# Splitting the attention-branch output hand-over into two halves, moving its tanh scratch buffer, and reordering the delta-rule preparation turns

A Trainium2 kernel in raw Bass, reviewed for correctness before it was run.

## The reference

~~~python
import math
import jax
import jax.numpy as jnp
from jax import lax
import numpy as np
D_MODEL = 2048
BATCH = 1
SEQ = 256
DEPTH = 2
CHUNK = 64
GDN_HEADS = 8
GDN_HEAD_DIM = 128
GDN_WIDTH = GDN_HEADS * GDN_HEAD_DIM
GDN_CONV = 4
CONV_WIDTH = 1024
CONV_KERNEL = 31
ATT_HEADS = 8
ATT_KV_HEADS = 2
ATT_HEAD_DIM = 128
ATT_WIDTH = ATT_HEADS * ATT_HEAD_DIM
ATT_KV_WIDTH = ATT_KV_HEADS * ATT_HEAD_DIM
IDX_HEADS = 8
IDX_HEAD_DIM = 64
TOPK_MAX = 256
QBLOCK = 128
REL_BUCKETS = 32
REL_MAX_DIST = 128
N_BRANCH = 3
EPS = 1e-6
IN_SPLITS = (3 * GDN_WIDTH, GDN_WIDTH, GDN_HEADS, GDN_HEADS, 2 * CONV_WIDTH, CONV_WIDTH,
             ATT_WIDTH, ATT_KV_WIDTH, ATT_KV_WIDTH, ATT_WIDTH, IDX_HEADS * IDX_HEAD_DIM,
             IDX_HEAD_DIM, IDX_HEADS, N_BRANCH * D_MODEL)
N_IN = sum(IN_SPLITS)
kernel_name = 'hybrid_gdn_conformer_dsa_trunk'
def rms_norm(x, g):
    xf = x.astype(jnp.float32)
    y = xf * lax.rsqrt(jnp.mean(xf * xf, axis=-1, keepdims=True) + EPS)
    return (y * g.astype(jnp.float32)).astype(x.dtype)
def layer_norm(x, g, b):
    xf = x.astype(jnp.float32)
    mu = jnp.mean(xf, axis=-1, keepdims=True)
    var = jnp.mean(jnp.square(xf - mu), axis=-1, keepdims=True)
    y = (xf - mu) * lax.rsqrt(var + EPS)
    return (y * g.astype(jnp.float32) + b.astype(jnp.float32)).astype(x.dtype)
def l2_norm(x):
    xf = x.astype(jnp.float32)
    return xf * lax.rsqrt(jnp.sum(xf * xf, axis=-1, keepdims=True) + EPS)
def causal_depthwise_conv(x, w):
    k = w.shape[0]
    return lax.conv_general_dilated(
        x, w[:, None, :].astype(x.dtype), window_strides=(1,), padding=[(k - 1, 0)],
        dimension_numbers=('NWC', 'WIO', 'NWC'), feature_group_count=x.shape[-1])
def split_columns(p):
    outs = []
    start = 0
    for size in IN_SPLITS:
        outs.append(p[..., start:start + size])
        start += size
    return outs
def t5_bucket(rel):
    nb = REL_BUCKETS // 2
    max_exact = nb // 2
    offset = jnp.where(rel > 0, nb, 0)
    n = jnp.abs(rel)
    nf = jnp.maximum(n, 1).astype(jnp.float32)
    large = max_exact + (jnp.log(nf / max_exact) / math.log(REL_MAX_DIST / max_exact)
                         * (nb - max_exact)).astype(jnp.int32)
    large = jnp.minimum(large, nb - 1)
    return offset + jnp.where(n < max_exact, n, large)
def gated_delta_rule(q, k, v, g, beta):
    bsz, seq, nh, dk = q.shape
    dv = v.shape[-1]
    nc = seq // CHUNK
    f32 = jnp.float32
    def chunks(t):
        return t.astype(f32).reshape(bsz, nc, CHUNK, nh, -1).transpose(0, 1, 3, 2, 4)
    qc = chunks(q) * (dk ** -0.5)
    kc = chunks(k)
    vc = chunks(v)
    gc = jnp.cumsum(chunks(g[..., None])[..., 0], axis=-1)
    bc = chunks(beta[..., None])
    pos = jnp.arange(CHUNK)
    incl = pos[:, None] >= pos[None, :]
    strict = pos[:, None] > pos[None, :]
    decay = jnp.exp(jnp.where(incl, gc[..., :, None] - gc[..., None, :], -jnp.inf))
    kb = kc * bc
    a_strict = jnp.where(strict, jnp.einsum('bnhid,bnhjd->bnhij', kb, kc) * decay, 0.0)
    eye = jnp.eye(CHUNK, dtype=f32)
    t_inv = lax.linalg.triangular_solve(eye + a_strict, jnp.broadcast_to(eye, a_strict.shape),
                                        left_side=True, lower=True)
    u = t_inv @ (vc * bc)
    w = t_inv @ (kb * jnp.exp(gc)[..., None])
    intra = jnp.where(incl, jnp.einsum('bnhid,bnhjd->bnhij', qc, kc) * decay, 0.0)
    def step(state, inp):
        q_i, k_i, u_i, w_i, g_i, a_i = inp
        v_new = u_i - w_i @ state
        o_i = (q_i * jnp.exp(g_i)[..., None]) @ state + a_i @ v_new
        g_last = g_i[..., -1]
        k_dec = k_i * jnp.exp(g_last[..., None] - g_i)[..., None]
        state = state * jnp.exp(g_last)[..., None, None] + jnp.einsum('bhcd,bhce->bhde', k_dec, v_new)
        return state, o_i
    xs = tuple(jnp.moveaxis(t, 1, 0) for t in (qc, kc, u, w, gc, intra))
    s0 = jnp.zeros((bsz, nh, dk, dv), f32)
    _, o = lax.scan(step, s0, xs)
    return o.transpose(1, 0, 3, 2, 4).reshape(bsz, seq, nh, dv).astype(v.dtype)
def dsa_sparse_attention(q, k, v, q_idx, k_idx, w_idx, rel_bias):
    bsz, seq = q.shape[:2]
    topk = min(TOPK_MAX, seq // 4)
    nblk = seq // QBLOCK
    grp = ATT_HEADS // ATT_KV_HEADS
    key_pos = jnp.arange(seq)
    f32 = jnp.float32
    k_idx_f = k_idx.astype(f32)
    def block(i):
        start = i * QBLOCK
        qb = lax.dynamic_slice_in_dim(q, start, QBLOCK, axis=1)
        qib = lax.dynamic_slice_in_dim(q_idx, start, QBLOCK, axis=1).astype(f32)
        wib = lax.dynamic_slice_in_dim(w_idx, start, QBLOCK, axis=1).astype(f32)
        qpos = start + jnp.arange(QBLOCK)
        s_idx = jnp.einsum('bqhd,bsd->bqhs', qib, k_idx_f) * (IDX_HEAD_DIM ** -0.5)
        score = jnp.einsum('bqh,bqhs->bqs', wib * (IDX_HEADS ** -0.5), jax.nn.relu(s_idx))
        admissible = (key_pos[None, :] // CHUNK) <= (qpos[:, None] // CHUNK)
        score = jnp.where(admissible[None], score, -jnp.inf)
        _, sel = lax.top_k(score, topk)
        valid = (sel // CHUNK) <= (qpos[None, :, None] // CHUNK)
        kg = jax.vmap(lambda kk, ii: kk[ii])(k, sel).astype(f32)
        vg = jax.vmap(lambda vv, ii: vv[ii])(v, sel).astype(f32)
        qg = qb.reshape(bsz, QBLOCK, ATT_KV_HEADS, grp, ATT_HEAD_DIM).astype(f32)
        logits = jnp.einsum('bqhgd,bqnhd->bqhgn', qg, kg) * (ATT_HEAD_DIM ** -0.5)
        bias = rel_bias[t5_bucket(sel - qpos[None, :, None])].astype(f32)
        bias = bias.reshape(bsz, QBLOCK, topk, ATT_KV_HEADS, grp).transpose(0, 1, 3, 4, 2)
        logits = jnp.where(valid[:, :, None, None, :], logits + bias, -jnp.inf)
        p = jax.nn.softmax(logits, axis=-1)
        o = jnp.einsum('bqhgn,bqnhd->bqhgd', p, vg)
        return o.reshape(bsz, QBLOCK, ATT_WIDTH).astype(q.dtype)
    out = lax.map(block, jnp.arange(nblk))
    return out.transpose(1, 0, 2, 3).reshape(bsz, seq, ATT_WIDTH)
def setup_inputs(seed: int = 0) -> dict:
    key = jax.random.key(seed)
    ks = jax.random.split(key, 24)
    d = D_MODEL
    def nrm(k, shape, scale):
        return jax.random.normal(k, shape, jnp.float32) * scale
    return {
        'x': nrm(ks[0], (BATCH, SEQ, d), 1.0),
        'c': nrm(ks[1], (BATCH, d), 1.0),
        'rel_bias': nrm(ks[2], (REL_BUCKETS, ATT_HEADS), 0.5),
        'w_ada': nrm(ks[3], (DEPTH, d, 3 * d), 0.5 * d ** -0.5),
        'b_ada': nrm(ks[4], (DEPTH, 3 * d), 0.02),
        'norm_g': 1.0 + nrm(ks[5], (DEPTH, d), 0.02),
        'w_in': nrm(ks[6], (DEPTH, d, N_IN), d ** -0.5),
        'b_gate': nrm(ks[7], (DEPTH, N_BRANCH * d), 0.02),
        'conv_a_w': nrm(ks[8], (DEPTH, GDN_CONV, 3 * GDN_WIDTH), GDN_CONV ** -0.5),
        'a_log': jnp.log(jax.random.uniform(ks[9], (DEPTH, GDN_HEADS), jnp.float32, 1.0, 16.0)),
        'dt_bias': -4.0 + nrm(ks[10], (DEPTH, GDN_HEADS), 0.5),
        'gdn_norm_g': 1.0 + nrm(ks[11], (DEPTH, GDN_HEAD_DIM), 0.02),
        'w_proj_a': nrm(ks[12], (DEPTH, GDN_WIDTH, d), GDN_WIDTH ** -0.5),
        'conv_b_w': nrm(ks[13], (DEPTH, CONV_KERNEL, CONV_WIDTH), CONV_KERNEL ** -0.5),
        'conv_b_b': nrm(ks[14], (DEPTH, CONV_WIDTH), 0.02),
        'ln_b_g': 1.0 + nrm(ks[15], (DEPTH, CONV_WIDTH), 0.02),
        'ln_b_b': nrm(ks[16], (DEPTH, CONV_WIDTH), 0.02),
        'w_proj_b': nrm(ks[17], (DEPTH, CONV_WIDTH, d), CONV_WIDTH ** -0.5),
        'q_norm_g': 1.0 + nrm(ks[18], (DEPTH, ATT_HEAD_DIM), 0.02),
        'k_norm_g': 1.0 + nrm(ks[19], (DEPTH, ATT_HEAD_DIM), 0.02),
        'w_proj_c': nrm(ks[20], (DEPTH, ATT_WIDTH, d), ATT_WIDTH ** -0.5),
        'w_out': nrm(ks[21], (DEPTH, d, d), d ** -0.5),
    }
def reference(x, c, rel_bias, w_ada, b_ada, norm_g, w_in, b_gate, conv_a_w, a_log, dt_bias,
              gdn_norm_g, w_proj_a, conv_b_w, conv_b_b, ln_b_g, ln_b_b, w_proj_b, q_norm_g,
              k_norm_g, w_proj_c, w_out):
    bsz, seq, _ = x.shape
    f32 = jnp.float32
    cond = jax.nn.silu(c)
    for layer in range(DEPTH):
        shift, scale, gate = jnp.split((cond @ w_ada[layer] + b_ada[layer])[:, None, :], 3, axis=-1)
        h = rms_norm(x, norm_g[layer]) * (1.0 + scale) + shift
        (qkv_a, z_a, beta_raw, alpha_raw, glu_in, z_b, q_c, k_c, v_c, z_c,
         q_i, k_i, w_i, gate_raw) = split_columns(h @ w_in[layer])
        qkv_a = jax.nn.silu(causal_depthwise_conv(qkv_a, conv_a_w[layer]))
        q_a, k_a, v_a = (t.reshape(bsz, seq, GDN_HEADS, GDN_HEAD_DIM) for t in jnp.split(qkv_a, 3, axis=-1))
        beta = jax.nn.sigmoid(beta_raw.astype(f32))
        g = -jnp.exp(a_log[layer].astype(f32)) * jax.nn.softplus(alpha_raw.astype(f32) + dt_bias[layer])
        o_a = gated_delta_rule(l2_norm(q_a), l2_norm(k_a), v_a, g, beta)
        y_a = rms_norm(o_a, gdn_norm_g[layer]).reshape(bsz, seq, GDN_WIDTH) * jax.nn.silu(z_a)
        a_half, b_half = jnp.split(glu_in, 2, axis=-1)
        u = causal_depthwise_conv(a_half * jax.nn.sigmoid(b_half), conv_b_w[layer]) + conv_b_b[layer]
        y_b = jax.nn.silu(layer_norm(u, ln_b_g[layer], ln_b_b[layer])) * jax.nn.silu(z_b)
        q_c = rms_norm(q_c.reshape(bsz, seq, ATT_HEADS, ATT_HEAD_DIM), q_norm_g[layer])
        k_c = rms_norm(k_c.reshape(bsz, seq, ATT_KV_HEADS, ATT_HEAD_DIM), k_norm_g[layer])
        v_c = v_c.reshape(bsz, seq, ATT_KV_HEADS, ATT_HEAD_DIM)
        o_c = dsa_sparse_attention(q_c, k_c, v_c, q_i.reshape(bsz, seq, IDX_HEADS, IDX_HEAD_DIM),
                                   k_i, w_i, rel_bias)
        y_c = o_c * jax.nn.silu(z_c)
        g_a, g_b, g_c = jnp.split(jax.nn.sigmoid(gate_raw + b_gate[layer]), 3, axis=-1)
        merged = (g_a * (y_a @ w_proj_a[layer]) + g_b * (y_b @ w_proj_b[layer])
                  + g_c * (y_c @ w_proj_c[layer]))
        x = x + gate * (merged @ w_out[layer])
    return x
_drawn_inputs = setup_inputs
def setup_inputs(seed=0):
    import zlib
    import numpy as np
    out = dict(_drawn_inputs(seed))
    spreads = {}
    factors = {'rel_bias': 4.21,
     'b_ada': 3.475,
     'norm_g': 7.317,
     'b_gate': 8.0,
     'gdn_norm_g': 8.0,
     'conv_b_b': 8.0,
     'ln_b_g': 8.0,
     'ln_b_b': 8.0,
     'q_norm_g': 8.0,
     'k_norm_g': 8.0}
    for name, (base, spread) in spreads.items():
        noise = np.random.default_rng([zlib.crc32(name.encode()), seed]).standard_normal(out[name].shape)
        drawn = base * np.exp(spread * noise) if base else spread * noise
        out[name] = jnp.asarray(drawn.astype(out[name].dtype))
    for name, factor in factors.items():
        out[name] = (out[name] * factor).astype(out[name].dtype)
    return out
~~~

## The kernel before

This version passed the check below.

Parts that the change does not touch are left out, as marked.

~~~python
from contextlib import ExitStack
import math
import numpy as np
import concourse.bass as bass
from concourse import mybir
F32 = mybir.dt.float32
F32R = mybir.dt.float32r
ALU = mybir.AluOpType
ACT = mybir.ActivationFunctionType
AX = mybir.AxisListType
P = 128
D = 2048
T = 256
DEPTH = 2
KT = D // P
HEADS = 8
CHUNK = 64
NCH = T // CHUNK
TT = T // P
TAPS_A = 4
TAPS_B = 31
CW = 1024
CT = CW // P
KVH = 2
IH, IDIM = 8, 64
TOPK = 64
BUCKETS = 32
EPS = 1e-6
NEG = -3.0e38
TAKEN = -3.39e38
COL = {}
# ... lines 32 to 37 left out
N_IN = _at
MISC = IDIM + 3 * HEADS
MH = IDIM
HK = 2
GW = 512
HC = P * HK * GW
RING = 4
SPLITS = 4 * RING
STAGES = 8
G_IN = KT // HK
G_PR = CT // HK
GROUPS = 2 + 1 + 1 + 4 + 6 + 2 + 2 + 2 + 12 + 12 + 4
HCL = 36 * G_IN + 12 * G_PR
PAR = {}
# ... lines 52 to 57 left out
NP = _at
BASE = 16
LEVELS = 2
CON = {}
# ... lines 62 to 66 left out
NCONST = _at
# ... lines 68 to 105 left out
def trunk(nc, xt, cvec, rel_bias, w_ada, w_in, w_pa, w_pb, w_pc, w_out, b_gate, params, consts, hot, out):
    ctx = ExitStack()
    with ctx:
# ... lines 109 to 150 left out
        mtok = sb("mtok", 98, [TT, D])
        yh = sb("yh", 114, [CT, T], F32R)
        yl = sb("yl", 122, [CT, T], F32R)
        qkv = sb("qkv", 130, [24, T])
# ... lines 155 to 170 left out
        pt = sb("pt", 162, [TT, HEADS, P])
        oc = sb("oc", 170, [CT, T])
        mraw = sb("mraw", 187, [KT, MISC])
        mh = sb("mh", 187, [KT, MISC], F32R, KT * MISC * 4)
        ml = sb("ml", 187, [KT, MISC], F32R, 2 * KT * MISC * 4)
        mrow = sb("mrow", 205, [T])
        glt = sb("glt", 162, [4, T])
        glt1 = sb("glt1", 166, [4, T])
        cacc = sb("cacc", 192, [4, T])
        ctan = sb("ctan", 196, [4, T])
        zs = [sb("zs0", 187, [CT, T]), sb("zs1", 195, [CT, T])]
        zt = sb("zt", 203, [4, T])
        zsc = sb("zsc", 98, [CT, T])
        ztc = sb("ztc", 114, [4, T])
        nsq = [sb("nsq0", 195, [4, T]), sb("nsq1", 199, [4, T])]
        kn = sb("kn", 187, [2, T])
        vs = sb("vs", 191, [2, T])
        vb = sb("vb", 193, [2, TT, P])
        kbg = sb("kbg", 195, [2, TT, P])
        nn = sb("nn", 197, [4, CHUNK])
        tm = sb("tm", 199, [4, CHUNK])
        um = sb("um", 201, [4, CHUNK])
        xm = sb("xm", 189, [4, CHUNK])
        dec = sb("dec", 190, [4, CHUNK])
        gb = sb("gb", 205, [4, P])
        dd = sb("dd", 199, [4, CHUNK])
        rows = sb("rows", 174, [BASE, 4, BASE])
        step = sb("step", 178, [4, BASE])
        egr = sb("egr", 203, [4, P])
        state = sb("state", 187, [HEADS, P])
# ... lines 201 to 214 left out
        ps = nc.alloc_psum_tensor("ps", [P, 8, 512], F32)
        pb = [ps[:, 4 + n, :] for n in range(4)]
        rstp = ps[:, 5, T:2 * T]
        skew = nc.dram_tensor("skew", (HEADS, P, 2 * T), F32, kind="Internal").ap()
        x1 = nc.dram_tensor("x1", (P, KT * T), F32, kind="Internal").ap()
        sems = {}
        def sem(name):
            if name not in sems:
                sems[name] = ctx.enter_context(nc.semaphore(name))
# ... lines 224 to 242 left out
        GATE = {"a": 0, "b": 1, "c": 2}
        SHIFT, SCALE, GATING = 0, 1, 2
        def merged_ps(q):
            return ps[:, MERGED_B[q]:MERGED_B[q] + 2, :].rearrange("p b (c t) -> p (b c) t", t=T)
        TURN = G_IN + G_PR
        UNIT_A, UNIT_S = 4, 3
        UNIT_W = (UNIT_A, 7, 11, KT - 1, KT)
        ADA_SIDE = 2
        NORM = (2, 0, 1, 3)
        SCALE_AT = {(0, 4): 4, (0, 6): 5, (0, 7): 6, (1, 1): 7, (1, 3): 8, (1, 5): 9, (1, 7): 10,
# ... lines 253 to 256 left out
        def turn_units(layer, br, last):
            if br == "b":
                part = (layer, GATING, UNIT_A) if not last else (layer + 1, SHIFT, 0)
            elif br == "a":
                part = (layer + 1, SHIFT, UNIT_A) if not last else (layer + 1, SCALE, 0)
            return part if br != "c" and part[0] < DEPTH else None
        CONV_EARLY, CONV_MISC = 23, 16
        SHIFT_T, SCALE_T, MERGED_T = 7, 5, 4
        MERGED_B = (0, 4, 6, 2)
        PREP_K, PREP_QK = 1, 6
        INV_X = [18, 21]
        INV_Y = [19, 22]
        HALF = CHUNK // 2
        CHUNKS = (slice(0, CHUNK), slice(CHUNK, 2 * CHUNK))
# ... lines 271 to 277 left out
        def _(sp):
# ... lines 279 to 303 left out
            for layer in range(DEPTH):
# ... lines 305 to 310 left out
                def group(src, col, hc, n=G_IN, units=()):
                    for j in range(n):
                        stream(src, col, j * HK, hc + j, j % RING)
                        if j in units:
                            units[j]()
                def mod_load(l, part, kt, u, s):
                    sp.wait_ge(sem("mod_used"), u + 1)
                    sp.dma_start(modw[s][:], w_ada[l, bass.ds(kt * P, P), part * D:(part + 1) * D]
# ... lines 319 to 435 left out
        def _(act):
            A = nc.scalar
# ... lines 438 to 441 left out
            def rounds(hc, n, s0=0):
                for j in range(n):
# ... lines 444 to 446 left out
                    act.wait_ge(sem("w_used"), hc + (j + 1))
                    A.copy(wh[:, s], raw[:, s]).then_inc(sem("w_rounded"), 1)
            def root_mean(layer):
                act.wait_ge(sem("ss_ready"), layer + 1)
# ... lines 451 to 461 left out
            for h in range(HEADS):
                act.wait_ge(sem("bias_mm"), h + 1)
                if h + 4 < HEADS:
                    bias_row(h + 4)
                A.copy(stage[h // 6][:, h % 6, :], ps[:, h % 4, :]).then_inc(sem("bias_row"), 1)
            act.wait_ge(sem("x_landed"), 16)
            act.wait_ge(sem("eps_ready"), 1)
# ... lines 469 to 473 left out
            for layer in range(DEPTH):
# ... lines 475 to 488 left out
                if layer == 0:
# ... lines 490 to 498 left out
                    act.wait_ge(sem("w_used"), hc)
                    A.copy(glt[:], pairv(0)).then_inc(gemm_free[0], 1)
                    rounds(hc, 2)
                    act.wait_ge(sem("w_used"), hc + 2)
                    tanh_half(pairv(1), pairv(1)).then_inc(sem("glt_ready"), 1)
                    rounds(hc + 2, 2, 2)
                    act.wait_ge(sem("w_used"), hc + RING)
                    A.copy(glt1[:], pairv(2)).then_inc(sem("glu_moved"), 1)
                    rounds(hc + RING, G_IN)
                    hc += RING + G_IN
                    act.wait_ge(sem("w_used"), hc)
                    tanh_half(pairv(3), pairv(3)).then_inc(sem("glt_ready"), 1)
                else:
# ... lines 512 to 515 left out
                    for i in range(2):
                        rounds(hc, G_IN)
                        act.wait_ge(sem("w_used"), hc + G_IN)
                        act.wait_ge(sem("glt_free"), 2 * layer + i + 1)
                        A.copy(glt[:], pairv(0)).then_inc(gemm_free[0], 1)
                        rounds(hc + G_IN, G_IN)
                        hc += 2 * G_IN
                        act.wait_ge(sem("w_used"), hc)
                        tanh_half(pairv(1), pairv(1)).then_inc(sem("glt_ready"), 1)
                for n, dst in enumerate((qk[:, 0:4], qk[:, 4:8], None, qi[:])):
# ... lines 526 to 528 left out
                    if n == 1:
                        act.wait_ge(sem("misc_landed"), 32 * L1)
                        A.copy(mh[:], mraw[:]).then_inc(sem("mh_ready"), 1)
                    if n == 0:
                        act.wait_ge(sem("hT_ready"), G_IN * L1)
# ... lines 534 to 536 left out
                    elif n == 2:
                        kpart = ps[:, 0, :].rearrange("p (c t) -> p c t", t=T)
                        A.activation(sqk[:, 8:10], kpart, ACT.Square).then_inc(sem("sqk_ready"), 1)
                        A.copy(qk[:, 8:10], kpart)
                        A.copy(vt[:], ps[:, 1, :].rearrange("p (c t) -> p c t", t=T)).then_inc(gemm_free[0], 1)
                    else:
                        A.copy(dst, pairv(1)).then_inc(gemm_free[1], 1)
                act.wait_ge(sem("misc_done"), L1)
                A.copy(mrow[0:MISC, :], pb[0][0:MISC, 0:T]).then_inc(sem("mrow_ready"), 1)
                A.copy(ki[0:64, :], pb[0][0:64, 0:T]).then_inc(sem("ki_ready"), 1)
                act.wait_ge(sem("ki_ready"), L1)
                act.dma_start(ki[64:128, :], ki[0:64, :]).then_inc(sem("ki_copied"), 16)
# ... lines 549 to 579 left out
                def attend_pt(qb):
                    act.wait_ge(sem("pt_done"), 2 * layer + qb + 1)
                    for kt in range(qb + 1):
                        last = A.copy(pt[:, kt, :, :],
                                      ps[:, 4 + 2 * kt:6 + 2 * kt, :].rearrange("p b (c t) -> p (b c) t", t=P))
                    last.then_inc(sem("pt_ready"), 1)
                def attend_out(qb):
                    act.wait_ge(sem("pv_done"), 2 * layer + qb + 1)
                    A.copy(oc[:, :, qb * P:(qb + 1) * P], ps[:, 4:6, :].rearrange("p b (c t) -> p (b c) t", t=P)
                           ).then_inc(sem("oc_ready"), 1)
                def norm_sq(n):
                    act.wait_ge(sem("silu_done"), L1)
                    if n >= 2:
                        act.wait_ge(sem("normed"), 4 * layer + n - 1)
                    at = 4 * NORM[n]
                    A.activation(nsq[n % 2][:], qkv[:, at:at + 4], ACT.Square).then_inc(sem("nsq_ready"), 1)
                def norm_rs(n):
                    act.wait_ge(sem("norm_ss"), 4 * layer + n + 1)
                    A.activation(nsq[n % 2][:], ps[:, 6:8, :].rearrange("p b (c t) -> p (b c) t", t=T), ACT.Ln,
                                 bias=epsb[:, 1:2])
                    A.drain()
                    A.activation(nsq[n % 2][:], nsq[n % 2][:], ACT.Exp, scale=-0.5).then_inc(sem("nrs_ready"), 1)
                steps = [attend_relu, attend_exp, attend_pt, attend_out]
                for n in range(8):
                    if n < 5:
                        rounds(hc, RING)
                        steps[n % 4](n // 4)
                        rounds(hc + RING, RING)
                    elif n == 6:
                        rounds(hc, 1)
                        attend_exp(1, 0, 4)
                        rounds(hc + 1, 1, 1)
                        attend_exp(1, 4, HEADS)
                        rounds(hc + 2, 3, 2)
                        attend_pt(1)
# ... lines 615 to 617 left out
                        act.wait_ge(sem("conv_a"), 6 * layer + n)
                        tanh_half(ctan[:], cacc[:]).then_inc(sem("conv_a_tanh"), 1)
                    else:
                        norm_sq(0)
                        norm_sq(1)
                        rounds(hc, 1)
                        attend_out(1)
                        norm_rs(0)
                        rounds(hc + 1, 2, 1)
                        norm_sq(2)
                        norm_rs(1)
                        rounds(hc + 3, 2, 3)
                        norm_sq(3)
                        norm_rs(2)
                        rounds(hc + 5, 2, 1)
                        norm_rs(3)
                        rounds(hc + 7, 1, 3)
                    hc += 2 * RING
                    if 1 <= n <= 6 and n != 5:
                        act.wait_ge(sem("conv_a"), 6 * layer + n)
                        tanh_half(ctan[:], cacc[:]).then_inc(sem("conv_a_tanh"), 1)
                    if n >= 6:
                        act.wait_ge(sem("w_used"), hc)
                        act.wait_ge(sem("zt_free"), 6 * layer + n - 5)
                        tanh_half(ztc[:], pairv(n % 2)).then_inc(sem("zt_ready"), 1)
                act.wait_ge(sem("yc_ready"), L1)
                A.copy(yh[:], oc[:]).then_inc(sem("yh_ready"), 1)
                def gate_tanh(i, n):
                    act.wait_ge(sem("gate_sum"), i + (n + 1))
                    act.wait_ge(sem("gate_free"), i + (n + 1))
                    tanh_half(gate[:], ps[:, 0:2, :]).then_inc(sem("gate_ready"), 1)
                    act.wait_ge(sem("gate_ready"), i + (n + 1))
                    act.sem_inc(gemm_free[0], 1)
                with act.Fori(0, 4) as i:
                    n1 = i + (4 * layer + 1)
                    at = i * TURN + hc
                    rounds(at, 2)
                    act.wait_ge(sem("prep_d"), n1)
                    A.activation(nn[:], nn[:], ACT.Exp, scale=-1.0)
                    A.activation(dec[:], dec[:], ACT.Exp)
                    A.activation(egr[:], pb[0].rearrange("p (c t) -> p c t", t=P), ACT.Exp
                                 ).then_inc(sem("prep_exp"), 1)
                    rounds(at + 2, G_IN - 1, 2)
                    gate_tanh(i, 12 * layer)
                    rounds(at + G_IN + 1, G_PR - 1, 1)
                    act.wait_ge(sem("prep_uw"), n1)
                    for c, r in enumerate(CHUNKS):
                        last = A.copy(wT[:, bass.ds(i * 2, 2), :, r],
                                      pb[2 + c][:, 0:4 * CHUNK].rearrange("p (a c t) -> p a c t", a=2, t=CHUNK))
                    last.then_inc(sem("prep_wT"), 1)
                hc += 4 * TURN
                proj_end = hc
                def scan_out(c):
                    act.wait_ge(sem("scan_o"), 4 * layer + c + 1)
                    A.copy(qg[:, :, c * CHUNK:(c + 1) * CHUNK], pb[2].rearrange("p (h t) -> p h t", t=CHUNK)
                           ).then_inc(sem("scan_os"), 1)
                def z_tanh(n, used):
# ... lines 675 to 708 left out
                act.wait_ge(sem("w_used"), proj_end)
                A.copy(yh[:], ub[:]).then_inc(sem("yh_ready"), 1)
                rounds(hc + 13, 3, 1)
                hc += 2 * G_IN
# ... lines 713 to 719 left out
                act.wait_ge(sem("w_used"), hc)
                A.copy(yh[:], qg).then_inc(sem("yh_ready"), 1)
                with act.Fori(0, 3) as i:
                    rounds(i * TURN + hc, G_IN)
# ... lines 724 to 727 left out
                def merged_high(q):
                    act.wait_ge(sem("merged_turned"), 4 * layer + q + 1)
                    A.copy(ah[:, 4 * q:4 * q + 4], merged_ps(q)).then_inc(sem("mgh_ready"), 1)
                for q in range(G_PR):
                    rounds(hc + 3 * TURN + G_IN + q, 1, q)
# ... lines 733 to 748 left out
                if layer < DEPTH - 1:
                    rounds(hc, 3)
                    A.activation(craw[:, 0:1], epsb[:, 0:1], ACT.Sqrt)
                    for half in range(2):
                        act.wait_ge(sem("x_half"), half + 1)
                        at = 12 + 2 * half
                        A.activation(merged[:, at:at + 2], xs[:, at:at + 2], ACT.Square
# ... lines 756 to 759 left out
        def _(pe):
            M = nc.tensor
# ... lines 762 to 813 left out
            pe.wait_ge(sem("con_landed"), 16)
            def sum_squares(layer, q, half=None):
                pe.wait_ge(sem("sq_ready"), 4 * layer + q + 1 + (half or 0))
                for kt in range(4 * q + 2 * (half or 0), 4 * q + (4 if half is None else 2 * half + 2)):
                    mm = M.matmul(pb[1][:, 0:T], ones, merged[:, kt], start=kt == 0, stop=kt == KT - 1)
# ... lines 819 to 829 left out
            def ada_sum(q):
# ... lines 831 to 835 left out
                mm.then_inc(sem("ada_turned"), 1)
            def mod_sum(part, half, n):
                for j in range(2 * n, 2 * n + 2):
                    mm = M.matmul(pb[0][:, part * KT + j:part * KT + j + 1], acc[:, half, j * P:(j + 1) * P],
# ... lines 840 to 844 left out
            H = (ah, al)
            Y = (yh, yl)
            for layer in range(DEPTH):
# ... lines 848 to 898 left out
                def index_scores(qb):
# ... lines 900 to 905 left out
                    else:
                        pe.wait_ge(sem("oc_ready"), 2 * layer + 1)
                    for h in range(IH):
                        r = slice(64 * (h % 2), 64 * (h % 2) + 64)
# ... lines 910 to 960 left out
                with pe.Fori(0, 4) as i:
# ... lines 962 to 987 left out
                    def prep_qk():
                        pe.wait_ge(sem("prep_kvs"), n1)
                        block4(pb[2], lambda o, a, t, m: M.matmul(
                            o, kn[:, a, t], qkv[:, bass.ds(i * 2 + a, 1), t].rearrange("p a t -> p (a t)"),
                            start=True, stop=True)).then_inc(sem("prep_s"), 1)
                    def inv_x(lv):
                        pe.wait_ge(sem("inv_u"), n1 * (LEVELS + 1) + (lv - LEVELS))
                        pe.sem_inc(sem("inv_turns"), 1)
                        for m in range(4):
# ... lines 997 to 999 left out
                        mm.then_inc(sem("inv_x"), 1)
                    def inv_y(lv):
                        pe.wait_ge(sem("inv_xs"), n1 * LEVELS + (lv + 1 - LEVELS))
                        pe.wait_ge(sem("inv_t"), n1 * LEVELS + (lv + 1 - LEVELS))
                        pe.sem_inc(sem("inv_turns"), 1)
                        for m in range(4):
# ... lines 1006 to 1015 left out
                    def prep_uw():
                        pe.wait_ge(sem("inv_u"), n1 * (LEVELS + 1))
                        pe.sem_inc(sem("inv_turns"), 1)
                        for m in range(4):
# ... lines 1020 to 1038 left out
                def ln_sum():
                    pe.wait_ge(sem("inv_u"), (LEVELS + 1) * 4 * L1)
                    pe.wait_ge(sem("prep_wT"), 4 * L1 + 1)
                    pe.wait_ge(sem("ln_tiles"), L1)
                    M.matmul(pb[3][:, 0:T], ones, lss[:, 0], start=True, stop=True).then_inc(sem("ln_sum"), 1)
                def ln_var():
# ... lines 1045 to 1136 left out
        def _(dve):
            V = nc.vector
            def done(s):
                V.drain().then_inc(sem(s), 1)
            def pairv(pair):
# ... lines 1142 to 1181 left out
            def mod_unit(kt, u, s, which, last=KT - 1, first=UNIT_A):
# ... lines 1183 to 1193 left out
                unit.then_inc(sem("mod_used"), 1)
            def mods_from(layer, part):
                dst = gout[:] if part == GATING else mods[:, part * KT:(part + 1) * KT]
                return V.tensor_tensor(dst, pb[0][:, part * KT:(part + 1) * KT],
# ... lines 1198 to 1220 left out
            for layer in range(DEPTH):
# ... lines 1222 to 1271 left out
                def glu(i):
# ... lines 1273 to 1279 left out
                    done("glt_free")
                def conv_b(half, n0, n1):
                    for n in range(n0, n1):
                        for ct in range(4 * half, 4 * half + 4):
# ... lines 1284 to 1290 left out
                        V.drain()
                def conv_b_out(half):
                    for ct in range(4 * half, 4 * half + 4):
                        V.tensor_scalar(ub[:, ct], ps[:, 4 + ct // 2, (ct % 2) * T:(ct % 2 + 1) * T], 0.5,
# ... lines 1295 to 1384 left out
                def conv_a(i):
# ... lines 1386 to 1397 left out
                    last.then_inc(gemm_free[i % 2], 1)
                    done("conv_a")
                def silu_a(i):
                    dve.wait_ge(sem("conv_a_tanh"), 6 * layer + i + 1)
# ... lines 1402 to 1419 left out
                silu_a(5)
                done("silu_done")
                hc += 6 * G_IN
                def z_silu(n, half, zbuf):
                    dve.wait_ge(sem("zt_ready"), 6 * layer + n + 1)
                    tanh = ztc if n < 2 else zt
                    V.scalar_tensor_tensor(zbuf[:, 4 * half:4 * half + 4], tanh[:], 1.0, pairv(half), ALU.add,
                                           ALU.mult).then_inc(gemm_free[half], 1)
                    done("zt_free")
                def gate_add(i, at, n):
                    dve.wait_ge(sem("gbias_landed"), (i + (n + 1)) * 16)
                    dve.wait_ge(sem("w_used"), i * TURN + (at + G_IN))
                    V.tensor_tensor(ps[:, 0:2, :], ps[:, 0:2, :], spread(gbias[:], 1, [P, TT, GW]), ALU.add
                                    ).then_inc(sem("gate_sum"), 1)
                    done("gbias_free")
                def merge(i, at, n, first):
                    dve.wait_ge(sem("gate_ready"), i + (n + 1))
# ... lines 1437 to 1441 left out
                    else:
                        V.scalar_tensor_tensor(o, gate[:], 1.0, o, ALU.add, ALU.mult)
                        V.drain()
                        V.tensor_tensor(dst, dst, o, ALU.add).then_inc(gemm_free[1], 1)
                    done("gate_free")
                    dve.sem_inc(sem("merge_done"), 1)
                def prep_inputs(i):
# ... lines 1449 to 1452 left out
                def prep_turn(i):
                    n1 = i + (4 * layer + 1)
                    def scal(t, n=P, r=slice(0, P)):
                        return spread(t[r, :, bass.ds(i * 2, 2)].rearrange("p c a -> p a c"), 3,
                                      [r.stop - r.start, 2, TT, n])
# ... lines 1458 to 1461 left out
                    near = pb[1][:, 4 * CHUNK:].rearrange("p (m t) -> p m t", t=CHUNK)
                    td, tc, uc, nd = (pb[3][:, x0:x1].rearrange("p (m t) -> p m t", m=4)
                                      for x0, x1 in ((0, 64), (64, 192), (192, 320), (320, 384)))
                    def over4(name, n):
                        return spread(c_(name), 1, [P, 4, n])
                    dve.wait_ge(sem("prep_rows"), n1)
                    for r in CHUNKS:
                        V.tensor_tensor(dd[r].rearrange("p (a c) t -> p a c t", a=2), bank(0)[r, :, :, r],
                                        scal(gc[:, 0], CHUNK, r), ALU.subtract)
                    V.drain()
                    V.tensor_tensor(nn[:], dd[:], over4("above", CHUNK), ALU.max)
                    V.tensor_tensor(dec[:], dd[:], over4("below", CHUNK), ALU.min).then_inc(sem("prep_d"), 1)
                    dve.wait_ge(sem("prep_kv"), n1)
                    V.tensor_tensor(vb[:], bank(3), scal(hbeta), ALU.mult)
                    V.tensor_tensor(kbg[:], bank(2), scal(beg), ALU.mult)
                    V.tensor_tensor(kdec[:, bass.ds(i * 2, 2), :].rearrange("p a (c t) -> p a c t", c=TT), bank(2),
                                    scal(kde), ALU.mult).then_inc(sem("prep_kvs"), 1)
                    if i == 0:
                        split_yc(0)
                        split_yc(1)
                    dve.wait_ge(sem("prep_gram"), n1)
                    gram = narrow(1).rearrange("p (a c) t -> p a c t", a=2)
                    V.tensor_tensor(gram, gram, scal(beta, CHUNK), ALU.mult)
                    V.drain()
                    dve.wait_ge(sem("prep_exp"), n1)
                    V.tensor_tensor(narrow(1), narrow(1), nn[:], ALU.mult)
                    V.drain()
                    V.tensor_tensor(near, narrow(1), over4("same", CHUNK), ALU.mult)
                    V.drain()
                    V.tensor_reduce(nd, near.rearrange("p m (b s) -> p m s b", s=BASE), AX.X, ALU.add)
                    V.tensor_copy(td, over4("eye", BASE))
                    V.tensor_copy(nn[:], narrow(1))
                    V.drain()
                    for k in range(BASE - 1, 0, -1):
                        V.stream_shuffle(rows[:, k], nd, mask=[p // BASE * BASE + k for p in range(2 * BASE)])
                    V.drain()
                    for k in range(BASE - 1, 0, -1):
                        V.tensor_tensor(step[:, :, 0:k], rows[:, k, :, 0:k],
                                        td[:, :, k:k + 1].broadcast_to([P, 4, k]), ALU.mult)
                        V.drain()
                        V.tensor_tensor(td[:, :, 0:k], td[:, :, 0:k], step[:, :, 0:k], ALU.subtract)
                        V.drain()
                    V.tensor_tensor(tc.rearrange("p m (u s) -> p m u s", u=2), spread(td, 2, [P, 4, 2, BASE]),
                                    over4("odd", 2 * BASE).rearrange("p m (u s) -> p m u s", u=2), ALU.mult)
                    V.tensor_tensor(tm[:].rearrange("p m (b s) -> p m b s", s=BASE), spread(td, 2, [P, 4, 4, BASE]),
                                    over4("same", CHUNK).rearrange("p m (b s) -> p m b s", s=BASE), ALU.mult
                                    ).then_inc(sem("inv_t"), 1)
                    V.drain()
                    V.transpose(pb[3][:, 192:320], pb[3][:, 64:192])
                    V.drain()
                    V.tensor_tensor(um[:].rearrange("p m (b s) -> p m b s", b=2), spread(uc, 2, [P, 4, 2, 2 * BASE]),
                                    over4("pair", CHUNK).rearrange("p m (b s) -> p m b s", b=2), ALU.mult
                                    ).then_inc(sem("inv_u"), 1)
                    dve.wait_ge(sem("prep_s"), n1)
                    for r in CHUNKS:
                        V.tensor_tensor(aT[r, bass.ds(i * 2, 2)], bank(2)[r, :, :, r],
                                        dec[r].rearrange("p (a c) t -> p a c t", a=2), ALU.mult)
                    V.tensor_copy(elast[:, bass.ds(i * 2, 2), :],
                                  egr[:].rearrange("p (a c) (x t) -> p a (c x) t", a=2, t=CHUNK)[:, :, :, CHUNK - 1])
                    q = qkv[:, bass.ds(i * 2, 2), :]
                    V.tensor_tensor(q, q, egr[:].rearrange("p (a c) t -> p a (c t)", a=2), ALU.mult)
                    if i == 2:
                        ln_tiles()
                    gate_add(i, hc, 12 * layer)
                    for lv in range(LEVELS):
                        dve.wait_ge(sem("inv_x"), n1 * LEVELS + (lv + 1 - LEVELS))
                        V.tensor_tensor(xm[:], narrow(0), spread(c_("level", lv * CHUNK, CHUNK), 1, [P, 4, CHUNK]),
                                        ALU.mult).then_inc(sem("inv_xs"), 1)
                        dve.wait_ge(sem("inv_yu"), n1 * LEVELS + (lv + 1 - LEVELS))
                        u = halves(um[:], lv, 1)
                        V.tensor_tensor(u, u, pb[3][:, 0:4 * HALF].rearrange("p (m g s) -> p m g s", m=4, s=BASE << lv),
                                        ALU.subtract).then_inc(sem("inv_u"), 1)
                        if lv < LEVELS - 1:
                            dve.wait_ge(sem("inv_yt"), n1)
                            t = halves(tm[:], lv, 0)
                            V.tensor_tensor(t, t, pb[1][:, 0:4 * HALF].rearrange("p (m g s) -> p m g s", m=4,
                                                                                 s=BASE << lv),
                                            ALU.subtract).then_inc(sem("inv_t"), 1)
                    if i < 3:
                        prep_inputs(i + 1)
                    merge(i, hc, 12 * layer, True)
                    dve.wait_ge(sem("prep_uw"), n1)
                    V.tensor_copy(uu[:, bass.ds(i * 2, 2), :].rearrange("p a (c t) -> p a c t", c=TT), bank(1)
                                  ).then_inc(sem("uu_taken"), 1)
                def split_yc(half):
                    dve.wait_ge(sem("yh_ready"), 3 * layer + 1)
                    part = slice(4 * half, 4 * half + 4)
                    s = V.tensor_tensor(yl[:, part], oc[:, part], yh[:, part].bitcast(F32), ALU.subtract)
                    if half:
                        s.then_inc(sem("y_split"), 1)
                def ln_tiles():
                    V.tensor_reduce(lss[:, 0], ub[:].rearrange("p c t -> p t c"), AX.X, ALU.add
                                    ).then_inc(sem("ln_tiles"), 1)
                def norm_qk(*ms):
                    for m in ms:
                        part = slice(4 * NORM[m], 4 * NORM[m] + 4)
                        dve.wait_ge(sem("nrs_ready"), 4 * layer + m + 1)
                        V.scalar_tensor_tensor(qkv[:, part], qkv[:, part], P ** -0.5 if NORM[m] < 2 else 1.0,
                                               nsq[m % 2][:], ALU.mult, ALU.mult).then_inc(sem("normed"), 1)
                z_silu(0, 0, zsc)
                dve.wait_ge(sem("masks_landed"), 16)
                norm_qk(0, 1)
                V.drain()
                prep_inputs(0)
                dve.wait_ge(sem("oc_ready"), 2 * L1)
                V.scalar_tensor_tensor(oc[:, 0:4], oc[:, 0:4], 0.5, zsc[:, 0:4], ALU.mult, ALU.mult)
                norm_qk(2, 3)
                V.drain()
                z_silu(1, 1, zsc)
                hc += 2 * G_IN
                V.scalar_tensor_tensor(oc[:, 4:8], oc[:, 4:8], 0.5, zsc[:, 4:8], ALU.mult, ALU.mult)
                done("yc_ready")
                for i in range(4):
                    prep_turn(i)
                hc += 4 * TURN
                def scan_v(c):
                    tt, r = c // 2, slice(CHUNK * (c % 2), CHUNK * (c % 2) + CHUNK)
                    u = uu[r, :, tt * P:(tt + 1) * P]
                    if c == 0:
# ... lines 1581 to 1624 left out
                for ct in range(CT):
                    V.tensor_scalar(ub[:, ct], ub[:, ct], p_(layer, "ln_b", ct, 1), None, ALU.add)
                done("ln_out")
                z_silu(3, 1, zs[1])
                def gating_units(*n):
                    for m in n:
                        mod_unit(m, passes[0] + m, m % 2, 0, first=0)
                dve.wait_ge(sem("o_rms"), L1)
                V.scalar_tensor_tensor(qg, qg, p_(layer, "gdn_g"), ors[:], ALU.mult, ALU.mult)
                gating_units(0, 1)
                z_silu(4, 0, zs[0])
                dve.wait_ge(sem("yb_tanh"), L1)
                V.scalar_tensor_tensor(ub[:], lnt[:], 1.0, ub[:], ALU.add, ALU.mult)
                V.drain()
                V.scalar_tensor_tensor(ub[:], ub[:], 0.25, zs[1][:], ALU.mult, ALU.mult).then_inc(sem("yb_ready"), 1)
                dve.wait_ge(sem("yh_ready"), 3 * layer + 2)
                V.tensor_tensor(yl[:], ub[:], yh[:].bitcast(F32), ALU.subtract).then_inc(sem("y_split"), 1)
                gating_units(2, 3)
                z_silu(5, 1, zs[0])
                hc += 4 * G_IN
                V.scalar_tensor_tensor(qg, qg, 0.5, zs[0][:], ALU.mult, ALU.mult).then_inc(sem("ya_ready"), 1)
                def turn(i, br, n0, last_a=False):
                    plan = turn_units(layer, br, i == 3)
                    if plan:
                        l, part, kt = plan
                        at = passes[(part + 1) % 3] + kt
                        k0 = 0 if i == 3 else i * 4
                    def units(first, end):
                        for n in range(first, end):
                            if plan:
                                mod_unit(k0 + (kt + n), k0 + (at + n), n % 2, 0 if part == GATING else 1 - part,
                                         first={GATING: 0, SHIFT: UNIT_A, SCALE: UNIT_S}[part])
                    units(0, 2 if last_a else 3)
                    if last_a and layer < DEPTH - 1:
                        dve.wait_ge(sem("mod_summed"), 3 * layer + 2)
                        mods_from(layer + 1, SHIFT).then_inc(sem("shift_taken"), 1)
                    gate_add(i, hc, n0)
                    if last_a:
                        return units
                    units(3, 4)
                for i in range(4):
                    turn(i, "b", 12 * layer + 4)
                    merge(i, hc, 12 * layer + 4, False)
                hc += 4 * TURN
                dve.wait_ge(sem("yh_ready"), 3 * layer + 3)
                V.tensor_tensor(yl[:], qg, yh[:].bitcast(F32), ALU.subtract).then_inc(sem("y_split"), 1)
                dve.wait_ge(sem("mod_summed"), 3 * layer + 1)
                mods_from(layer, GATING)
                V.drain()
                V.tensor_scalar(gout[:], gout[:], 0.5, None, ALU.mult)
                last_layer = layer == DEPTH - 1
                for i in range(3):
                    turn(i, "a", 12 * layer + 8)
                    merge(i, hc, 12 * layer + 8, False)
                units = turn(3, "a", 12 * layer + 8, True)
                def merged_low(q):
                    dve.wait_ge(sem("mgh_ready"), 4 * layer + q + 1)
# ... lines 1682 to 1692 left out
                for j in range(4):
# ... lines 1694 to 1700 left out
                    for ct in range(4):
                        n = 4 * j + ct
                        o = ps[:, 2 * (j % 2) + ct // 2, (ct % 2) * T:(ct % 2 + 1) * T]
                        last = V.scalar_tensor_tensor(xs[:, n], o, gout[:, n:n + 1], xs[:, n], ALU.mult, ALU.add)
                        if j == 3 and not last_layer and ct % 2:
                            last.then_inc(sem("x_half"), 1)
                    if j == 3 and not last_layer:
                        done(f"gemm_free{j % 2}")
                    else:
                        last.then_inc(gemm_free[j % 2], 1)
                    done("x_done")
    return nc
def kernel(x, c, rel_bias, w_ada, b_ada, norm_g, w_in, b_gate, conv_a_w, a_log, dt_bias, gdn_norm_g, w_proj_a,
# ... lines 1714 to 1740 left out
    aps = {n: nc.dram_tensor(n, a.shape, F32, kind="ExternalInput").ap() for n, a in arrays.items()}
    aps["out"] = nc.dram_tensor("yt", (P, KT * T), F32, kind="ExternalOutput").ap()
# ... lines 1743 to 1747 left out
~~~

## The change

The change pulls the rounding and splitting of the attention branch's gated output forward. The first four channel tiles are scaled, copied to `yh` and subtracted into `yl` while the last z pass still runs, and only the second half stays on the path into the preparation turns. To allow this, `ztc` moves to the upper half of `yh`, and the copy gets its own semaphore `yc_high`, so that `yh_ready` counts two per layer. In the turns, ACT reaches its exponentials one weight round earlier, the identity copy into `td` runs while DVE would wait for the Gram matrix, and `ln_tiles` moves into a wait of the inversion.

~~~diff
--- before.py
+++ after.py
@@ -180,9 +180,9 @@
         ctan = sb("ctan", 196, [4, T])
         zs = [sb("zs0", 187, [CT, T]), sb("zs1", 195, [CT, T])]
         zt = sb("zt", 203, [4, T])
         zsc = sb("zsc", 98, [CT, T])
-        ztc = sb("ztc", 114, [4, T])
+        ztc = sb("ztc", 118, [4, T])
         nsq = [sb("nsq0", 195, [4, T]), sb("nsq1", 199, [4, T])]
         kn = sb("kn", 187, [2, T])
         vs = sb("vs", 191, [2, T])
         vb = sb("vb", 193, [2, TT, P])
@@ -598,8 +598,12 @@
                     A.activation(nsq[n % 2][:], ps[:, 6:8, :].rearrange("p b (c t) -> p (b c) t", t=T), ACT.Ln,
                                  bias=epsb[:, 1:2])
                     A.drain()
                     A.activation(nsq[n % 2][:], nsq[n % 2][:], ACT.Exp, scale=-0.5).then_inc(sem("nrs_ready"), 1)
+                def yc_high(half):
+                    act.wait_ge(sem("yc_ready"), 2 * layer + half + 1)
+                    part = slice(4 * half, 4 * half + 4)
+                    A.copy(yh[:, part], oc[:, part]).then_inc(sem("yc_high"), 1)
                 steps = [attend_relu, attend_exp, attend_pt, attend_out]
                 for n in range(8):
                     if n < 5:
                         rounds(hc, RING)
@@ -626,8 +630,9 @@
                         rounds(hc + 1, 2, 1)
                         norm_sq(2)
                         norm_rs(1)
                         rounds(hc + 3, 2, 3)
+                        yc_high(0)
                         norm_sq(3)
                         norm_rs(2)
                         rounds(hc + 5, 2, 1)
                         norm_rs(3)
@@ -639,10 +644,9 @@
                     if n >= 6:
                         act.wait_ge(sem("w_used"), hc)
                         act.wait_ge(sem("zt_free"), 6 * layer + n - 5)
                         tanh_half(ztc[:], pairv(n % 2)).then_inc(sem("zt_ready"), 1)
-                act.wait_ge(sem("yc_ready"), L1)
-                A.copy(yh[:], oc[:]).then_inc(sem("yh_ready"), 1)
+                yc_high(1)
                 def gate_tanh(i, n):
                     act.wait_ge(sem("gate_sum"), i + (n + 1))
                     act.wait_ge(sem("gate_free"), i + (n + 1))
                     tanh_half(gate[:], ps[:, 0:2, :]).then_inc(sem("gate_ready"), 1)
@@ -650,15 +654,15 @@
                     act.sem_inc(gemm_free[0], 1)
                 with act.Fori(0, 4) as i:
                     n1 = i + (4 * layer + 1)
                     at = i * TURN + hc
-                    rounds(at, 2)
+                    rounds(at, 1)
                     act.wait_ge(sem("prep_d"), n1)
                     A.activation(nn[:], nn[:], ACT.Exp, scale=-1.0)
                     A.activation(dec[:], dec[:], ACT.Exp)
                     A.activation(egr[:], pb[0].rearrange("p (c t) -> p c t", t=P), ACT.Exp
                                  ).then_inc(sem("prep_exp"), 1)
-                    rounds(at + 2, G_IN - 1, 2)
+                    rounds(at + 1, G_IN, 1)
                     gate_tanh(i, 12 * layer)
                     rounds(at + G_IN + 1, G_PR - 1, 1)
                     act.wait_ge(sem("prep_uw"), n1)
                     for c, r in enumerate(CHUNKS):
@@ -1475,10 +1479,10 @@
                     V.tensor_tensor(vb[:], bank(3), scal(hbeta), ALU.mult)
                     V.tensor_tensor(kbg[:], bank(2), scal(beg), ALU.mult)
                     V.tensor_tensor(kdec[:, bass.ds(i * 2, 2), :].rearrange("p a (c t) -> p a c t", c=TT), bank(2),
                                     scal(kde), ALU.mult).then_inc(sem("prep_kvs"), 1)
+                    V.tensor_copy(td, over4("eye", BASE))
                     if i == 0:
-                        split_yc(0)
                         split_yc(1)
                     dve.wait_ge(sem("prep_gram"), n1)
                     gram = narrow(1).rearrange("p (a c) t -> p a c t", a=2)
                     V.tensor_tensor(gram, gram, scal(beta, CHUNK), ALU.mult)
@@ -1488,9 +1492,8 @@
                     V.drain()
                     V.tensor_tensor(near, narrow(1), over4("same", CHUNK), ALU.mult)
                     V.drain()
                     V.tensor_reduce(nd, near.rearrange("p m (b s) -> p m s b", s=BASE), AX.X, ALU.add)
-                    V.tensor_copy(td, over4("eye", BASE))
                     V.tensor_copy(nn[:], narrow(1))
                     V.drain()
                     for k in range(BASE - 1, 0, -1):
                         V.stream_shuffle(rows[:, k], nd, mask=[p // BASE * BASE + k for p in range(2 * BASE)])
@@ -1519,12 +1522,12 @@
                     V.tensor_copy(elast[:, bass.ds(i * 2, 2), :],
                                   egr[:].rearrange("p (a c) (x t) -> p a (c x) t", a=2, t=CHUNK)[:, :, :, CHUNK - 1])
                     q = qkv[:, bass.ds(i * 2, 2), :]
                     V.tensor_tensor(q, q, egr[:].rearrange("p (a c) t -> p a (c t)", a=2), ALU.mult)
-                    if i == 2:
-                        ln_tiles()
                     gate_add(i, hc, 12 * layer)
                     for lv in range(LEVELS):
+                        if i == 2 and lv == LEVELS - 1:
+                            ln_tiles()
                         dve.wait_ge(sem("inv_x"), n1 * LEVELS + (lv + 1 - LEVELS))
                         V.tensor_tensor(xm[:], narrow(0), spread(c_("level", lv * CHUNK, CHUNK), 1, [P, 4, CHUNK]),
                                         ALU.mult).then_inc(sem("inv_xs"), 1)
                         dve.wait_ge(sem("inv_yu"), n1 * LEVELS + (lv + 1 - LEVELS))
@@ -1543,9 +1546,9 @@
                     dve.wait_ge(sem("prep_uw"), n1)
                     V.tensor_copy(uu[:, bass.ds(i * 2, 2), :].rearrange("p a (c t) -> p a c t", c=TT), bank(1)
                                   ).then_inc(sem("uu_taken"), 1)
                 def split_yc(half):
-                    dve.wait_ge(sem("yh_ready"), 3 * layer + 1)
+                    dve.wait_ge(sem("yc_high"), 2 * layer + half + 1)
                     part = slice(4 * half, 4 * half + 4)
                     s = V.tensor_tensor(yl[:, part], oc[:, part], yh[:, part].bitcast(F32), ALU.subtract)
                     if half:
                         s.then_inc(sem("y_split"), 1)
@@ -1559,13 +1562,15 @@
                         V.scalar_tensor_tensor(qkv[:, part], qkv[:, part], P ** -0.5 if NORM[m] < 2 else 1.0,
                                                nsq[m % 2][:], ALU.mult, ALU.mult).then_inc(sem("normed"), 1)
                 z_silu(0, 0, zsc)
                 dve.wait_ge(sem("masks_landed"), 16)
-                norm_qk(0, 1)
-                V.drain()
-                prep_inputs(0)
                 dve.wait_ge(sem("oc_ready"), 2 * L1)
                 V.scalar_tensor_tensor(oc[:, 0:4], oc[:, 0:4], 0.5, zsc[:, 0:4], ALU.mult, ALU.mult)
+                done("yc_ready")
+                norm_qk(0, 1)
+                V.drain()
+                prep_inputs(0)
+                split_yc(0)
                 norm_qk(2, 3)
                 V.drain()
                 z_silu(1, 1, zsc)
                 hc += 2 * G_IN
@@ -1636,9 +1641,9 @@
                 dve.wait_ge(sem("yb_tanh"), L1)
                 V.scalar_tensor_tensor(ub[:], lnt[:], 1.0, ub[:], ALU.add, ALU.mult)
                 V.drain()
                 V.scalar_tensor_tensor(ub[:], ub[:], 0.25, zs[1][:], ALU.mult, ALU.mult).then_inc(sem("yb_ready"), 1)
-                dve.wait_ge(sem("yh_ready"), 3 * layer + 2)
+                dve.wait_ge(sem("yh_ready"), 2 * layer + 1)
                 V.tensor_tensor(yl[:], ub[:], yh[:].bitcast(F32), ALU.subtract).then_inc(sem("y_split"), 1)
                 gating_units(2, 3)
                 z_silu(5, 1, zs[0])
                 hc += 4 * G_IN
@@ -1665,9 +1670,9 @@
                 for i in range(4):
                     turn(i, "b", 12 * layer + 4)
                     merge(i, hc, 12 * layer + 4, False)
                 hc += 4 * TURN
-                dve.wait_ge(sem("yh_ready"), 3 * layer + 3)
+                dve.wait_ge(sem("yh_ready"), 2 * layer + 2)
                 V.tensor_tensor(yl[:], qg, yh[:].bitcast(F32), ALU.subtract).then_inc(sem("y_split"), 1)
                 dve.wait_ge(sem("mod_summed"), 3 * layer + 1)
                 mods_from(layer, GATING)
                 V.drain()
~~~

## The check

The check is the build for the chip, then a run in the instruction-level simulator with its race detector on. The run must end, and the outputs must be finite and agree with the reference within bounds. The ways it can end:

A. it passes
B. a data race: two accesses to the same memory (SBUF, PSUM or DRAM) that nothing orders, a PSUM bank conflict among them
C. a semaphore race: a wait that different increments can meet, or an increment or clear that is not ordered with a wait and can change what the wait sees
D. deadlock or hang: instructions wait on each other for ever, whether the build finds the cycle, the simulator stops, or the run times out
E. NaN or inf turns up in an output or on the way
F. wrong values: finite, but they differ from the reference by more than the check allows
G. a read of memory that was never written or still holds another tile's data, or an access out of bounds
H. the build refuses the kernel: no space, an operand or instruction that the hardware rules do not allow, or a check of the builder such as low-precision accumulation
I. the chip stops the program with an error

## The review, before the run

**`ztc` at 118.** `yh` covers 114 to 122 KiB, so `yh[:, 0:4]` is 114–118 and the new `ztc` is exactly `yh[:, 4:8]`. `yc_high(0)` therefore does not touch the live tanh. The second tanh waits `zt_free` at `6 * layer + 2`, after `z_silu(0, 0, zsc)` has read the first. `yc_high(1)` overwrites `ztc` only after the second `done("yc_ready")`, which drains behind `z_silu(1, 1, zsc)`. The lower half is safe against older tenants, because the old `ztc` was written there earlier on the same engine.

The upper half was formerly written only after attention had finished; now it is written at the end of `n == 6`. `attend_pt(1)` precedes that write, so the probabilities, logits and index scores are consumed. A token-major V buffer would still be read by the PV matmuls. Its address is not shown, so this place deserves the least trust.

**`yl[:, 0:4]` written earlier.** `split_yc(0)` follows `wait_ge(sem("oc_ready"), 2 * L1)` and `yc_high`. PV is complete, so attention data at 122–126 is dead.

**Counts.**
- `yc_ready`: two DVE drains per layer, with ACT waiting for 2·layer+1 and 2·layer+2.
- `yc_high`: two ACT copies per layer, with matching DVE waits.
- `yh_ready`: the remaining copies are of `ub` and `qg`; DVE waits become 2·layer+1 and 2·layer+2, reaching 4 in layer 1.
- `y_split`: still three per layer. Its first increment is on `split_yc(1)`, behind `split_yc(0)` and several drains.
- An unshown PE wait on `yh_ready` with the old factor three would hang. `y_split` already implies the high half, so PE most likely waits on that.

**Deadlock in pass 7.** `norm_qk(0, 1)` now stands behind `oc_ready`, but ACT runs `attend_out(1)` before `norm_rs(0)`, so this adds no new edge. Before `yc_high(0)` ACT needs `normed` at 4·layer+1, `norm_ss` at 4·layer+2 and `w_used` up to hc+5. DVE supplies the first before `split_yc(0)`. PE cannot need `norm_sq(3)` sooner than before. `split_yc(0)` then waits for a copy whose inputs DVE has already released.

**Weight rounds.** 1 + 8 + 3 = 12 = `TURN`; the old split was 2 + 7 + 3. The slots run 0, then 1,2,3,0,1,2,3,0, then 1,2,3, as before. ACT waits for `prep_d` one round sooner. The round that waits for `w_used` = at+1 refills a four-slot ring, so PE has rounded chunks through at. `prep_rows` should come before PE needs the next one, since `PREP_K` is 1.

**`td` moved up.** `td` is `pb[3][:, 0:64]`, and `vb` reads all of `bank(3)` just before. This is write-after-read on DVE, in order, with `kbg` and `kdec` between and no drain. The later instruction cannot overtake the read. PE is finished with this bank at `prep_kv` and returns only in the inversion. The Gram matrix is in `pb[1]` and the qk product in `pb[2]`, so there is no bank collision of the kind the Trainium skill's PSUM page describes. Several drains stand before the first read of `td`, and `nd`, at columns 320–384, is disjoint.

**`oc` and `rows`.** `rows` at 174 aliases `oc[:, 4:8]`. `split_yc(1)` still precedes the `stream_shuffle` in turn 0 with drains between, and its `yc_high` wait covers ACT's read.

**`oc`, `zsc` read-after-write.** `z_silu` ends in `done("zt_free")`, a drain, before `oc[:, 0:4]` is scaled; `done("yc_ready")` drains before ACT and `split_yc(0)` read it.

**`ln_tiles`.** It is still issued in turn 2. `ln_sum` waits for all four turns' `inv_u`, so PE reads `lss` after the write.

**Numerics, shapes.** The same operations run on the same values in halves of [4, T]. F32R rounding is still done by ACT's copy, and nothing becomes uninitialised.

Chances: A 72, B 12, C 2, D 6, E 1, F 2, G 2, H 2, I 1.
Forecast: A

## The result

The version failed with a data race.

~~~text
RaceCondition: Single-core race (core 0)
WRITE(ps) without proper synchronization with prior op READ(ps) which is DVE instruction #583, but this WRITE is only synchronized with DVE instructions through #580.
Prior Instruction I-18071 : DVE TensorTensor wait:S[prep_kv]>=1 out=[dt.float32@vb_118_set:[[512, 128], [1, 512]]] in=[dt.float32@ps_set+3584:[[4096, 128], [1, 512]], dt.float32@hbeta_63_set:[[16, 128], [1, 2], [8, 2], [0, 128]]] op=AluOpType.mult 
Current Instruction I-18074 : DVE TensorCopy out=[dt.float32@ps_set+3584:[[4096, 128], [1, 64]]] in=[dt.float32@con_54_set+800:[[944, 128], [0, 4], [1, 16]]] 
~~~

## The repair

A later version passed the same check. Against the failing version:

~~~diff
--- before.py
+++ after.py
@@ -1474,25 +1474,25 @@
                                         scal(gc[:, 0], CHUNK, r), ALU.subtract)
                     V.drain()
                     V.tensor_tensor(nn[:], dd[:], over4("above", CHUNK), ALU.max)
                     V.tensor_tensor(dec[:], dd[:], over4("below", CHUNK), ALU.min).then_inc(sem("prep_d"), 1)
                     dve.wait_ge(sem("prep_kv"), n1)
                     V.tensor_tensor(vb[:], bank(3), scal(hbeta), ALU.mult)
                     V.tensor_tensor(kbg[:], bank(2), scal(beg), ALU.mult)
                     V.tensor_tensor(kdec[:, bass.ds(i * 2, 2), :].rearrange("p a (c t) -> p a c t", c=TT), bank(2),
                                     scal(kde), ALU.mult).then_inc(sem("prep_kvs"), 1)
-                    V.tensor_copy(td, over4("eye", BASE))
                     if i == 0:
                         split_yc(1)
                     dve.wait_ge(sem("prep_gram"), n1)
                     gram = narrow(1).rearrange("p (a c) t -> p a c t", a=2)
                     V.tensor_tensor(gram, gram, scal(beta, CHUNK), ALU.mult)
                     V.drain()
+                    V.tensor_copy(td, over4("eye", BASE))
                     dve.wait_ge(sem("prep_exp"), n1)
                     V.tensor_tensor(narrow(1), narrow(1), nn[:], ALU.mult)
                     V.drain()
                     V.tensor_tensor(near, narrow(1), over4("same", CHUNK), ALU.mult)
                     V.drain()
                     V.tensor_reduce(nd, near.rearrange("p m (b s) -> p m s b", s=BASE), AX.X, ALU.add)
                     V.tensor_copy(nn[:], narrow(1))
                     V.drain()
                     for k in range(BASE - 1, 0, -1):
~~~

## Which parts matter

Each of these was run through the same check:

- only the part of the repair at lines 1490 to 1490 (from `dve.wait_ge(sem("prep_exp"), n1)`) of the failing version: failed with a data race, as before

## Why

**The fault.** The change moved `V.tensor_copy(td, over4("eye", BASE))` up to stand directly behind the three operand products. `td` is `pb[3][:, 0:64]`. Three DVE instructions earlier, `V.tensor_tensor(vb[:], bank(3), scal(hbeta), ALU.mult)` reads all 512 columns of the same bank. This is a write after a read on one engine, and no drain or semaphore wait stands between the two.

**How the message comes about.** The prior instruction I-18071 is the `vb` product, reading `ps_set+3584` over 512 columns. Element 3584 is 7 × 512, so this is bank 7, which is `pb[3]`. The current instruction I-18074 is a DVE TensorCopy to `ps_set+3584`, 64 elements per partition, which is the `td` copy. The two instructions between, I-18072 and I-18073, fit the `kbg` and `kdec` products, which read `bank(2)`.

The wait in the message is `S[prep_kv]>=1`. Since `n1 = i + (4 * layer + 1)`, this is turn 0 of layer 0, the first time the code is reached.

The detector calls the read DVE instruction #583 and says the write is synchronised only through #580. Counting back from `vb` as #583, the write of `dec` is #582, the write of `nn` is #581, and the last write of `dd`, just before the `V.drain()`, is #580. The last ordering point before the copy was therefore a drain that precedes the read. Issue order on DVE does not count as ordering for this check.

In the version before, the copy stood behind the `tensor_reduce` into `nd`. Three drains lay between the `vb` read and the copy: after the `gram` product, after the product with `nn`, and after `near`.

**The repair.** It deletes the early copy and puts it back after the drain that follows `V.tensor_tensor(gram, gram, scal(beta, CHUNK), ALU.mult)`. That drain comes after the `vb` read, so the read is ordered before the write. The copy still runs before `dve.wait_ge(sem("prep_exp"), n1)`, so it can still overlap the wait for the exponentials, but no longer the wait for the Gram matrix that the change aimed at. The reads of `td` come later, behind further drains.

This is a real ordering and does not merely silence the detector. The repaired version passed the same check.

**What the partial run shows.** With only the new copy added before the `prep_exp` wait, the version failed with a data race as before, which fits the early copy still being there. Adding the later copy alone is thus not enough; the early copy must go or be ordered behind the read. Deleting it without adding the later copy was not run; `td` would then keep the remains of `bank(3)` instead of the identity, which should give wrong values.

**What has nothing to do with it.** The move of `ztc`, the `yc_high` halves, the new `yh_ready` counts, the shift of one weight round and the move of `ln_tiles` all stay as they were in the version that passed.

**Not settled.** A `V.drain()` directly before the early copy should also satisfy the detector, but it was not run. The report shows one race, in turn 0 of layer 0. Later turns repeat the same order of `vb` read and `td` copy, but the report says nothing of them.

## On a chip

Harm on a chip is not shown, and the checker may be the only one to object. The Trainium skill's PSUM page calls VectorE's queue strict FIFO, and its VectorE page measures stale results only for a read after a write, where one intervening DVE op removed them; here two ops stand between a read and a later write. The VectorE page measures no write-after-read case of this kind, so safety is likely but unproven.

## The review in hindsight

The review found the exact pair of instructions and then closed it wrongly. The step reads: "This is write-after-read on DVE, in order, with `kbg` and `kdec` between and no drain. The later instruction cannot overtake the read." It assumed that program order on one engine satisfies a check that runs with a race detector, although it had itself noted that no drain stands between the pair.

The code gave the hint. The old copy had three drains between the `vb` read and itself, and the change removed every one of them from that path. In the moved-up position the last drain before the copy is the one before `nn` and `dec`, which comes ahead of the read.

A later remark in the same paragraph, "Several drains stand before the first read of `td`", covers only the read after the copy and not the reuse of the bank before it.

The other findings hold as far as the check goes: the `ztc` move, the semaphore counts, the weight rounds, the pass-7 ordering and `ln_tiles` are all unchanged in the version that passed.

## What to carry to other kernels

When an instruction is moved earlier on the same engine, list the drains and waits it jumps over, and check both sides: the later reads of what it writes, and the earlier reads of what it overwrites. This check's race detector does not take issue order on VectorE as ordering, even with two instructions between, so for a write-after-read on a reused PSUM bank, look for a drain or a semaphore wait that orders the read before the write. Placing the moved instruction behind an existing drain that follows the read may keep part of the overlap without adding a new one.
